# A change to a kernel

A Trainium2 kernel in raw Bass. Each change is traced through the code before it is run; then its result is given, and at the end why.

## The inputs

From the reference program:

~~~python
D_MODEL = 2048
BATCH = 1
SEQ = 256
DEPTH = 2
DEC_BATCH = 1
DEC_SEQ = 64
PAST_LEN = 256
CHUNK = 64
N_A = (DEPTH + 1) // 2
N_C = DEPTH // 2
EPS = 1e-6
RET_HEADS = 8
RET_DK = 128
RET_DV = 128
RET_WIDTH = RET_HEADS * RET_DV
POOL_WINDOWS = (2, 4, 8, 16)
POOL_GROUPS = 4
POOL_WIDTH = D_MODEL // 2
POOL_GROUP_DIM = POOL_WIDTH // POOL_GROUPS
POOL_BUF = max(POOL_WINDOWS) - 1
IN_A = 2 * RET_HEADS * RET_DK + 2 * RET_WIDTH + POOL_WIDTH
ML_HEADS = 8
ML_DK = 128
ML_DV = 256
ML_QK = ML_HEADS * ML_DK
ML_V = ML_HEADS * ML_DV
ML_CONV = 4
IN_C = 2 * ML_QK + 2 * ML_V + 2 * ML_HEADS
D_FF = 5632
FFN_CONV = 3
kernel_name = 'streaming_retention_pool_mlstm_convffn'
_drawn_inputs = setup_inputs
def setup_inputs(seed: int = 0) -> dict:
    key = jax.random.key(seed)
    ks = iter(jax.random.split(key, 40))
    nrm = lambda shape, scale: scale * jax.random.normal(next(ks), shape, jnp.float32)
    return {
        'x_prompt': nrm((BATCH, SEQ, D_MODEL), 1.0),
        'x_sample': nrm((DEC_BATCH, DEC_SEQ, D_MODEL), 1.0),
        'state_ret': nrm((N_A, DEC_BATCH, RET_HEADS, RET_DK, RET_DV), 0.3),
        'cache_pool': nrm((N_A, DEC_BATCH, POOL_BUF, POOL_WIDTH), 1.0),
        'state_mlstm_C': nrm((N_C, DEC_BATCH, ML_HEADS, ML_DK, ML_DV), 0.3),
        'state_mlstm_n': nrm((N_C, DEC_BATCH, ML_HEADS, ML_DK), 0.3),
        'state_mlstm_m': nrm((N_C, DEC_BATCH, ML_HEADS), 1.0),
        'cache_mlstm_conv': nrm((N_C, DEC_BATCH, ML_CONV - 1, 2 * ML_QK), 1.0),
        'cache_ffn_conv': nrm((DEPTH, DEC_BATCH, FFN_CONV - 1, D_FF), 1.0),
        'norm_mix': 1.0 + nrm((DEPTH, D_MODEL), 0.02),
        'norm_ffn': 1.0 + nrm((DEPTH, D_MODEL), 0.02),
        'norm_final': 1.0 + nrm((D_MODEL,), 0.02),
        'w_in_a': nrm((N_A, D_MODEL, IN_A), D_MODEL ** -0.5),
        'w_pool': nrm((N_A, POOL_GROUPS, POOL_GROUP_DIM, POOL_GROUP_DIM), POOL_GROUP_DIM ** -0.5),
        'pool_scale': 1.0 + nrm((N_A, POOL_WIDTH), 0.1),
        'w_out_a': nrm((N_A, RET_WIDTH + POOL_WIDTH, D_MODEL), (RET_WIDTH + POOL_WIDTH) ** -0.5),
        'w_in_c': nrm((N_C, D_MODEL, IN_C), D_MODEL ** -0.5),
        'conv_c_w': nrm((N_C, ML_CONV, 2 * ML_QK), 0.5),
        'conv_c_b': nrm((N_C, 2 * ML_QK), 0.01),
        'b_i': nrm((N_C, ML_HEADS), 0.1),
        'b_f': jnp.linspace(3.0, 6.0, ML_HEADS, dtype=jnp.float32)[None, :] + nrm((N_C, ML_HEADS), 0.1),
        'ml_norm': 1.0 + nrm((N_C, ML_V), 0.02),
        'w_out_c': nrm((N_C, ML_V, D_MODEL), ML_V ** -0.5),
        'w_up': nrm((DEPTH, D_MODEL, D_FF), D_MODEL ** -0.5),
        'w_gate': nrm((DEPTH, D_MODEL, D_FF), D_MODEL ** -0.5),
        'ffn_conv_w': nrm((DEPTH, FFN_CONV, D_FF), 0.6),
        'ffn_conv_b': nrm((DEPTH, D_FF), 0.01),
        'w_down': nrm((DEPTH, D_FF, D_MODEL), D_FF ** -0.5),
    }
def setup_inputs(seed=0):
    import zlib
    import numpy as np
    out = dict(_drawn_inputs(seed))
    spreads = {}
    factors = {'norm_final': 2.91, 'ml_norm': 7.11, 'ffn_conv_b': 7.157}
    for name, (base, spread) in spreads.items():
        noise = np.random.default_rng([zlib.crc32(name.encode()), seed]).standard_normal(out[name].shape)
        drawn = base * np.exp(spread * noise) if base else spread * noise
        out[name] = __import__('jax').numpy.asarray(drawn.astype(out[name].dtype))
    for name, factor in factors.items():
        out[name] = (out[name] * factor).astype(out[name].dtype)
    return out
~~~

## The kernel

This version passes the check below. Parts that the changes do not touch are left out, as marked.

~~~python
from contextlib import ExitStack, contextmanager
import numpy as np
import concourse.bass as bass
from concourse import mybir
F32 = mybir.dt.float32
F32R = mybir.dt.float32r
ALU = mybir.AluOpType
ACT = mybir.ActivationFunctionType
P = 128
D_MODEL, SEQ, DEC_SEQ, PAST_LEN = 2048, 256, 64, 256
T = SEQ + DEC_SEQ
HEADS, DK = 8, 128
RET_DV, ML_DV = 128, 256
POOL_WIDTH, POOL_GROUPS, POOL_BUF = 1024, 4, 15
ML_CONV, FFN_CONV = 4, 3
D_FF, EPS = 5632, 1e-6
KT = D_MODEL // P
FT = D_FF // P
BLOCKS = (16, 16, 12)
RING = 4
UK, UM = 4, 2
UW = UK * UM * P
WIDE_LO = 512 - T
AHEAD = RING - 1
U_HEADS = 0
# ... lines 26 to 29 left out
U_ML = U_FFN0 + FFN_UNITS
U_GATES = U_ML + 4
GATE_UNITS = 2
# ... lines 33 to 48 left out
        self.at, self.width = {}, 0
    def add(self, name, width):
        self.at[name] = (self.width, width)
# ... lines 52 to 61 left out
CON = Layout()
# ... lines 63 to 66 left out
class Count:
    def __init__(self, sem):
        self.sem, self.base, self.n, self.i, self.per = sem, 0, 0, None, 0
    def inc(self, ins):
        ins.then_inc(self.sem, 1)
        self.n += 1
    def value(self):
        known = self.base + self.n
        return known if self.i is None else self.i * self.per + known
# ... lines 76 to 88 left out
    def __init__(self, first, i=None, per=0):
        assert per % RING == 0
        self.first, self.i, self.per = first, i, per
# ... lines 92 to 102 left out
def trunk_kernel(nc, x_in, weights, w_pool_in, cols_in, consts_in, ret_tables_in, ret_state_in, ml_state_in,
                 y_out, ret_out, pool_out, c_out, m_out, conv_out, ffn_out, m_scratch):
    with ExitStack() as ctx:
# ... lines 106 to 115 left out
        rt = sb("rt", T)
        sq_sum, sq_one = sb("sq_sum", T), sb("sq_one", T)
        std = sb("std", T)
# ... lines 119 to 122 left out
        HALF = T // 2
# ... lines 124 to 177 left out
        GW = GE - 2
        g_ext = piece(2 * GE, restart=True)
        g_conv, g_act = piece(2 * GW), piece(2 * GW)
        up = piece(2 * T)
        low_both = piece(4 * T)
        low_gate, low_up = low_both[:, 0:2 * T], low_both[:, 2 * T:4 * T]
        left, left_t = piece(4 * P), piece(4 * P)
# ... lines 185 to 194 stand in the diff
        def turned_block(turned, s, f):
            return turned[f * 32:(f + 1) * 32, 0:3 - s // 2, s, :]
        def token_rows(tok, s, f):
            return tok.rearrange("p (n c) -> p n c", n=3)[s * 32:(s + 1) * 32, 0:3 - s // 2, f * 32:(f + 1) * 32]
        def two(ap, width=T):
            return ap.rearrange("p (m t) -> p m t", m=2)
        def tile(ap, t):
            return ap[:, bass.ds(t * T, T)]
# ... lines 203 to 208 left out
        def highs(ap, t):
            return two(ap[:, bass.ds(t * 2 * T, 4 * T)], 2 * T)[:, :, 0:T]
        def lows(ap, t):
            return two(ap[:, bass.ds(t * 2 * T, 4 * T)], 2 * T)[:, :, T:2 * T]
        def col(name, i=0, at=0):
            return cols[:, bass.ds(i + (COL[name] + at), 1)]
        ident, ones = con[:, CON["ident"]:CON["ident"] + P], con[:, CON["ones"]:CON["ones"] + P]
        eps, eps4 = con[:, CON["eps"]:CON["eps"] + 1], con[:, CON["eps4"]:CON["eps4"] + 1]
        late = con[:, CON["late"]:CON["late"] + SEQ]
        def blocks(ap, width):
# ... lines 219 to 225 stand in the diff
            return gb[:, 2 * b:2 * b + 2, 0:T]
        def lows_of(b):
            return gb[:, 2 * b:2 * b + 2, T:T + WIDE_LO]
        left_bank = ab[:, 1, :].rearrange("p (u c) -> p u c", u=2)
        def both(ap):
            return ap.unsqueeze(1).to_broadcast([P, 2, T])
        def sems(text):
            return [sem(name) for name in text.split()]
# ... lines 234 to 236 left out
        zeros_ready, first_a_hi, first_w_hi, first_a, first_w = sems(
            "zeros_ready first_a_hi first_w_hi first_a first_w")
        mix_loaded, cols_loaded, con_loaded, w_pool_loaded, ret_table_loaded, ret_s0_loaded, c_loaded = sems(
            "mix_loaded cols_loaded con_loaded w_pool_loaded ret_table_loaded ret_s0_loaded c_loaded")
        ret_stored, c_stored, y_stored, rows_stored = sems("ret_stored c_stored y_stored rows_stored")
        hi_ready, lo_ready, unit_used, pair_taken = sems("hi_ready lo_ready unit_used pair_taken")
        a_hi_ready, a_ready, sq_done, pool_step = sems("a_hi_ready a_ready sq_done pool_step")
        norm_sum, norm_std, rt_ready = sems("norm_sum norm_std rt_ready")
        first_squares, first_sum, last_added, last_squares, z_ready, rt_half = sems(
            "first_squares first_sum last_added last_squares z_ready rt_half")
        dve_step, = sems("dve_step")
        qk_raw, qk_ready, ret_intra, v_tok_ready, ret_state, mix_ready = sems(
            "qk_raw qk_ready ret_intra v_tok_ready ret_state mix_ready")
        ret_scores, ret_summed, ret_sq_sum = sems("ret_scores ret_summed ret_sq_sum")
        v_turned, v_tok_act, k_turned, k_tok_ready, k_tok_act, gate_ready = sems(
            "v_turned v_tok_act k_turned k_tok_ready k_tok_act gate_ready")
        gate_tanh, ret_sq, ret_std, mix_hi = sems("gate_tanh ret_sq ret_std mix_hi")
        b_ready, = sems("b_ready")
        pooled_ready, pool_summed, pool_hi = sems("pooled_ready pool_summed pool_hi")
        conv_ready, up_ready, f_ready, gelu_ready, up_hi = sems("conv_ready up_ready f_ready gelu_ready up_hi")
        gates_dve, gates_act, gates_turned, gates_tok = sems(
            "gates_dve gates_act gates_turned gates_tok")
        rows_in_dram, m_loaded = sems("rows_in_dram m_loaded")
        qk_conv, qk_tanh_ready, qk_silu, late_ready, iw_ready, dw_ready, ml_intra, vm_tok_ready = sems(
            "qk_conv qk_tanh_ready qk_silu late_ready iw_ready dw_ready ml_intra vm_tok_ready")
        ml_scores, vm_turned, ml_summed, num_sq_ready, ml_state, ml_var, ml_std, ml_rs = sems(
# ... lines 263 to 270 stand in the diff
            out, f = [], 0
            for k in BLOCKS:
                down_unit, down_pair = unit0 + 4 * k, pair0 + k
                out.append((f, k, unit0, pair0, down_unit, down_pair))
                unit0, pair0, f = down_unit + KT // UM * (k // UK), down_pair + KT // UM, f + k
# ... lines 276 to 278 left out
        def _(sp):
            def load(u):
                if u.i is not None or u.first >= RING:
# ... lines 282 to 285 left out
            def loads(first, count):
                with sp.Fori(0, count // RING) as i:
                    for j in range(RING):
                        load(Unit(first + j, i, RING))
            def head_row(array, h):
                return array[bass.ds(h, 1)].rearrange("o p n -> p (o n)")
            def load_x(n, first, count):
                q = slice(first * T, (first + count) * T)
                sp.dma_start(x[:, q], x_in[:, q]).then_inc(x_loaded[n], 16)
            for k in range(UK):
                part = slice(k * UM * P, (k + 1) * UM * P)
# ... lines 297 to 324 left out
            first = U_HEADS + HEADS * 8 + 8
            loads(first, 8)
            sp.wait_ge(ret_state, HEADS)
            sp.dma_start(ret_out[HEADS - 1], s_new).then_inc(ret_stored, 16)
            loads(first + 8, U_FFN0 + 32 - first - 8)
# ... lines 330 to 335 left out
            def load_m(h):
                sp.dma_start(m_b, m_scratch[bass.ds(h, 1)].to_broadcast([P, TP])).then_inc(m_loaded, 16)
# ... lines 338 to 356 left out
            sp.wait_ge(ml_state, HEADS)
            sp.dma_start(c_out[HEADS - 1], c_new).then_inc(c_stored, 16)
            sp.dma_start(conv_out, conv_rows).then_inc(rows_stored, 16)
            sp.dma_start(m_out, g_m[0:HEADS, 0:2]).then_inc(rows_stored, 16)
# ... lines 361 to 384 stand in the diff
            def add_square(t, sem_, at):
                pool.wait_ge(pool_step, step.value())
                pool.wait_ge(sem_, at)
                pool.wait_ge(cols_loaded, 16)
                step.inc(nc.gpsimd.tensor_tensor(sq_one[:], tile(x, t), tile(x, t), ALU.mult))
                pool.wait_ge(pool_step, step.value())
                step.inc(nc.gpsimd.tensor_tensor(sq_sum[:], sq_sum[:], sq_one[:], ALU.add))
            def squares(norm, pair, pairs=KT // 2):
                if norm > 1:
                    pool.wait_ge(norm_sum, norm)
                step.inc(nc.gpsimd.memset(sq_sum[:], 0.0))
                with counted(pool, pairs, [(step, 4)]) as i:
                    for m in range(2):
                        add_square(i * 2 + m, pair_taken, i + (pair + 1))
                pool.wait_ge(pool_step, step.value())
                nc.gpsimd.tensor_copy(sq_one[:, 0:1], sq_sum[:, 0:1]).then_inc(sq_done, 1)
# ... lines 401 to 413 stand in the diff
                pe.wait_ge(lo_ready, u.number(1))
                if kg == 0 and taken is not None:
                    pe.wait_ge(pair_taken, taken)
                for m in range(outs):
                    for k in range(UK):
                        at = u.slot * UW + (k * outs + m) * P
                        hi, lo = high(act, kg * UK + k), low(act, kg * UK + k)
                        for n, (w, v) in enumerate(((w_hi, hi), (w_hi, lo), (w_lo, hi))):
# ... lines 422 to 432 left out
            def wide_quad(u, q, quads, act, taken, group, apart=False, fresh=None, out=left_bank):
                final, low_first = q == quads - 1, q % 2 == 1
# ... lines 435 to 440 left out
                def next_left():
                    if final:
# ... lines 443 to 449 left out
                def high_weights(p, ms=range(UM)):
                    if q == 0:
                        pe.wait_ge(pair_taken, taken + p)
                    for m in ms:
                        for k in range(UK):
                            at, t = u.plus(p).slot * UW + (k * UM + m) * P, (q * UK + k) * 2 * T
                            last = nc.tensor.matmul(gb[:, 2 * p + m, :], w_hi[:, at:at + P], act[:, t:t + 512],
                                                    start=q == k == 0, stop=final and low_first and k == UK - 1)
                    if low_first:
                        last.then_inc(unit_used, 1)
                def low_weights(p, ms=range(UM)):
                    pe.wait_ge(lo_ready, u.number(p + 1))
                    for m in ms:
                        for k in range(UK):
                            at, t = u.plus(p).slot * UW + (k * UM + m) * P, (q * UK + k) * 2 * T
                            last = nc.tensor.matmul(bank(p, m), w_lo[:, at:at + P], act[:, t:t + T],
                                                    start=False, stop=final and not low_first and k == UK - 1)
                    if not low_first:
                        last.then_inc(unit_used if UM - 1 in ms else last_half, 1)
                if apart and final:
# ... lines 470 to 487 left out
            def small(out, lhs, rhs, start=True, stop=True):
                return nc.tensor.matmul(out, lhs, rhs, start=start, stop=stop)
            def first_norm():
                pe.wait_ge(con_loaded, 16)
                pe.wait_ge(first_sum, 1)
                small(ab[:, 0, 0:T], ones, first_sq[:, 0:T]).then_inc(norm_sum, 1)
            def norm(k):
                pe.wait_ge(sq_done, k)
                small(ab[:, 0, 0:T], ones, sq_sum[:]).then_inc(norm_sum, 1)
            def turn(out, src, width, parts=P):
                return nc.tensor.transpose(out, src, ident[0:parts, 0:parts])
            def ret_scores_of(h):
# ... lines 500 to 502 left out
                small(ab[:, 2, SEQ + P:SC], k_pad[:, SEQ:3 * P], q_t[:, SEQ:T]).then_inc(ret_scores, 1)
# ... lines 504 to 518 left out
            def ret_square_sum(h):
                pe.wait_ge(ret_sq, h + 1)
                small(ab[:, 1, 0:T], ones, o_sq).then_inc(ret_sq_sum, 1)
# ... lines 522 to 646 left out
            def ml_scores_of(h):
# ... lines 648 to 654 left out
                small(ab[:, 2, TP:4 * P], k[:, s:s + P], q[:, s:s + P]).then_inc(ml_scores, 1)
# ... lines 656 to 663 left out
            def ml_sums(h):
# ... lines 665 to 668 left out
                small(ab[:, 0, 0:VW], sm_t[:, 0:P], v0)
                small(ab[:, 1, 0:VW], sm_t[:, P:SEQ], v0, stop=False)
                small(ab[:, 1, 0:VW], sm_t[:, SEQ:TP], v1, start=False)
                small(ab[:, 2, 0:VW], sm_t[:, TP:4 * P], v2, stop=False)
                small(ab[:, 2, 0:VW], q_iw, c_in, start=False)
                k0, k1, k2 = (kw_tok[:, n * P:(n + 1) * P] for n in range(3))
                small(ab[:, 3, 0:VW], k0, v0, stop=False)
                small(ab[:, 3, 0:VW], k1, v1, start=False)
                small(ab[:, 0, VW:VW + P], k2, v2[:, 0:P])
                small(ab[:, 1, VW:2 * VW - P], k2, v2[:, P:VW]).then_inc(ml_summed, 1)
# ... lines 679 to 685 left out
            for j in range(4):
                pe.wait_ge(a_ready, 16 + 2 * j + 2)
                unit(Unit(U_ML + j), j, 4, a, 0, PR_ML - 1)
                if j == 2:
                    norm(2)
# ... lines 691 to 721 left out
                        if j == 0:
                            ml_turn_h(i * 2 + (1 + d))
            pe.wait_ge(ml_state, HEADS)
# ... lines 725 to 740 stand in the diff
                if not u.exists:
                    return
                act.wait_ge(raw_loaded[u.slot], u.turn(16, 16))
                if u.i is not None or u.first >= RING:
                    act.wait_ge(unit_used, u.number(1 - RING))
                at = u.slot * UW
                nc.scalar.activation(w_hi[:, at:at + UW], raw[:, at:at + UW], ACT.Copy).then_inc(hi_ready, 1)
            def a_upper(p, weight, sem_, at):
                act.wait_ge(sem_, at)
                act.wait_ge(mix_loaded if weight == "mix0" else cols_loaded, 16)
                for m in range(2):
                    last = nc.scalar.activation(high(a, p * 2 + m), tile(x, p * 2 + m), ACT.Copy,
                                                scale=col(weight, p * 2, m))
                last.then_inc(a_hi_ready, 1)
            def norm(k):
                act.wait_ge(norm_sum, k + 1)
                nc.scalar.activation(std[:], ab[:, 0, 0:T], ACT.Sqrt, scale=1.0 / D_MODEL, bias=eps)\
                    .then_inc(norm_std, 1)
            def ret_gate(h):
                act.wait_ge(pair_taken, h * 2 + 2)
                nc.scalar.activation(tanh_g, z_g, ACT.Tanh, scale=0.5).then_inc(gate_tanh, 1)
            def ret_place_v(h):
                act.wait_ge(v_turned, h + 1)
                for s in (0, 2):
                    for f in range(4):
                        last = nc.scalar.activation(token_rows(v_tok, s, f), turned_block(v_blocks, s, f), ACT.Copy)
                last.then_inc(v_tok_act, 1)
            def ret_place_k(h):
                act.wait_ge(k_turned, h + 1)
                for s in (0, 2):
                    for f in range(4):
                        last = nc.scalar.activation(token_rows(k_tok, s, f), turned_block(k_blocks, s, f), ACT.Copy)
                last.then_inc(k_tok_act, 1)
            def ret_squares(h):
                act.wait_ge(ret_summed, h + 1)
                nc.scalar.activation(mix, ab[:, 3, 0:T], ACT.Copy)
                nc.scalar.activation(o_sq, ab[:, 3, 0:T], ACT.Square).then_inc(ret_sq, 1)
            def ret_std_of(h):
                act.wait_ge(ret_sq_sum, h + 1)
                nc.scalar.activation(o_std, ab[:, 1, 0:T], ACT.Sqrt, scale=4.0 / RET_DV, bias=eps4)\
                    .then_inc(ret_std, 1)
            def ret_mix(h):
                act.wait_ge(mix_ready, h + 1)
                act.wait_ge(cols_loaded, 16)
                nc.scalar.activation(high(b, h), mix, ACT.Copy).then_inc(mix_hi, 1)
# ... lines 786 to 795 left out
            def pool_upper(j):
                act.wait_ge(pool_summed, j + 1)
                for m in range(2):
                    last = nc.scalar.activation(high(b, HEADS + 2 * j + m), ab[:, 2 + m, 0:T], ACT.Copy,
                                                scale=col("pool_scale", 0, 2 * (POOL_GROUPS - 1 - j) + m))
# ... lines 801 to 856 left out
            def place_left(group, half):
                act.wait_ge(left_turned, group + 1)
                if half == 0:
                    act.wait_ge(left_added, group)
                for tokens in (2 * half, 2 * half + 1):
                    for feats in range(4):
                        last = nc.scalar.activation(left_t_blocks[feats * 32:(feats + 1) * 32, :, tokens, :],
                                                    left_blocks[tokens * 32:(tokens + 1) * 32, :, feats, :], ACT.Copy)
                last.then_inc(left_placed, 1)
            def out_groups(unit0, pair0, weight, extra, group):
# ... lines 867 to 879 left out
                a_upper(KT // UM - 2, weight, pair_taken, pair0 + KT // UM - 1)
# ... lines 881 to 884 left out
            def ffn_gelu(g):
                act.wait_ge(conv_ready, g + 1)
                nc.scalar.activation(g_act, g_conv, ACT.Gelu_apprx_tanh).then_inc(gelu_ready, 1)
            def ffn_upper(g, t):
                act.wait_ge(up_ready, g + 1)
                act.wait_ge(cols_loaded, 16)
# ... lines 891 to 897 stand in the diff
            def ffn(unit0, pair0, k_norm, g0, weight, next_weight, group):
                for n, (f, k, u0, p0, down_u, down_p) in enumerate(ffn_blocks(unit0, pair0)):
                    g = g0 + f // 2
                    for j in range(8):
                        split(Unit(u0 + AHEAD + j))
                        if j == 1 and n == 0:
                            a_upper(KT // UM - 1, weight, pair_taken, p0)
                        if j == 3 and n == 0:
                            norm(k_norm)
# ... lines 907 to 917 left out
                    quads = k // UK
                    final = n == len(BLOCKS) - 1
                    for j in range(2 * quads):
                        split(Unit(down_u + AHEAD + j))
# ... lines 922 to 927 stand in the diff
                        assert not final
                        with act.Fori(0, 3) as i:
                            for j in range(8):
# ... lines 931 to 933 left out
                    else:
                        for m in range(1, 4):
                            for j in range(2 * quads):
                                split(Unit(down_u + AHEAD + 2 * quads * m + j))
                                if j in (1, 2):
                                    done = 2 * m - 3 + j
                                    if next_weight:
                                        a_upper(done, next_weight, pair_taken, down_p + done + 1)
# ... lines 942 to 947 left out
                if next_weight:
                    a_upper(KT // UM - 2, next_weight, pair_taken, down_p + KT // UM - 1)
                else:
                    act.wait_ge(pair_taken, down_p + KT // UM - 1)
                    z_of(KT // UM - 2)
            ffn(U_FFN0, PR_FFN0, 1, 0, "ffn0", "mix1", OUT_GROUPS)
            H8 = slice(0, HEADS)
            def gates(j):
                if j == 0:
                    act.wait_ge(gates_dve, 1)
                    nc.scalar.activation(g_u[H8, :], g_e[H8, :], ACT.Exp, scale=-1.0).then_inc(gates_act, 1)
# ... lines 959 to 961 left out
                if j == 2:
                    act.wait_ge(gates_dve, 3)
                    nc.scalar.activation(g_pair[64:64 + HEADS, 0:T], g_e[H8, :], ACT.Exp, scale=-1.0)
                    nc.scalar.activation(g_rows[H8, T:T + 1], cols[H8, COL["m0"]:COL["m0"] + 1], ACT.Exp,
                                         bias=g_m[H8, 3:4]).then_inc(gates_act, 1)
                    nc.scalar.activation(g_pair[32:32 + HEADS, 0:SEQ], g_pair[H8, 0:SEQ], ACT.Exp,
                                         bias=g_m[H8, 2:3])
                    nc.scalar.activation(g_pair[32:32 + HEADS, SEQ:T], g_pair[H8, SEQ:T], ACT.Exp,
                                         bias=g_m[H8, 3:4]).then_inc(gates_act, 1)
            def qk_tanh_of(h):
                act.wait_ge(qk_conv, h + 1)
                nc.scalar.activation(two(qk_tanh, QW), qk, ACT.Tanh, scale=0.5).then_inc(qk_tanh_ready, 1)
            def ml_weights(h):
                act.wait_ge(late_ready, h + 1)
                nc.scalar.activation(iw_b, m_b[:, SEQ:T], ACT.Exp, scale=-1.0, bias=m_b[:, T + 1:T + 2])\
                    .then_inc(iw_ready, 1)
                nc.scalar.activation(dw, late_x, ACT.Exp, scale=-1.0).then_inc(dw_ready, 1)
# ... lines 979 to 981 left out
            def ml_std_of(h):
                act.wait_ge(ml_var, h + 1)
                nc.scalar.activation(m_std, m_std, ACT.Sqrt, scale=4.0).then_inc(ml_std, 1)
            def ml_h(h):
                act.wait_ge(ml_rs, h + 1)
                for n in range(3):
                    last = nc.scalar.activation(h_n[:, n * ML_DV:(n + 1) * ML_DV], ab[:, n, 0:ML_DV], ACT.Copy,
                                                scale=m_rs[:, n:n + 1])
                last.then_inc(h_ready, 1)
            def o_tanh_of(h):
                act.wait_ge(pair_taken, h * 3 + (PR_ML + 3))
                nc.scalar.activation(o_tanh, o_z, ACT.Tanh, scale=0.5).then_inc(o_tanh_ready, 1)
            def ml_upper(h):
                act.wait_ge(ml_y, h + 1)
                act.wait_ge(cols_loaded, 16)
                for m in range(2):
                    last = nc.scalar.activation(high(b, h * 2 + m), o_z[:, m * T:(m + 1) * T], ACT.Copy,
                                                scale=col("ml_norm", h * 2, m))
# ... lines 1000 to 1016 left out
            for j in range(12 + GATE_UNITS):
                split(Unit(U_ML + AHEAD + j))
                if j == 1:
                    a_upper(KT // UM - 1, "mix1", pair_taken, PR_ML)
                if j == 3:
                    norm(2)
# ... lines 1023 to 1040 left out
            with act.Fori(0, HEADS - 2) as i:
                for j in range(12):
                    split(Unit(U_ML + AHEAD + GATE_UNITS + 24 + j, i, 12))
                    ml_tail(i + 1, j)
# ... lines 1045 to 1059 stand in the diff
            V = nc.vector
            def own():
                dve.wait_ge(dve_step, step.value())
            def split(u):
# ... lines 1064 to 1067 left out
                if u.i is None and U_GATES <= u.first < U_GATES + GATE_UNITS:
# ... lines 1069 to 1080 left out
            def norm(k):
                dve.wait_ge(norm_std, k + 1)
                V.reciprocal(rt[:], std[:]).then_inc(rt_ready, 1)
                dve.wait_ge(rt_ready, k + 1)
# ... lines 1085 to 1102 left out
            def add_wide_to_x(p, b, units, taken):
                own()
                used(units)
                step.inc(V.tensor_tensor(two(tiles(x, p * 2)), banks(b), two(tiles(x, p * 2)), ALU.add))
                own()
                V.tensor_tensor(two(tiles(x, p * 2))[:, :, 0:WIDE_LO], lows_of(b),
                                two(tiles(x, p * 2))[:, :, 0:WIDE_LO], ALU.add).then_inc(pair_taken, 1)
                dve.wait_ge(pair_taken, taken)
            half = slice(0, P // 2), slice(P // 2, P)
            def ret_rotated(h, units, cos, sin):
                used(units)
                for dst, swap, m in ((q_t, q_swap, 0), (k_t, k_swap, 1)):
                    V.tensor_tensor(dst, bank(0, m), cos, ALU.mult)
                    V.tensor_tensor(swap[half[0], :], bank(0, m)[half[1], :], sin[half[1], :], ALU.mult)
# ... lines 1117 to 1128 left out
            def first_qk_scaled():
                dve.wait_ge(qk_raw, 1)
                V.tensor_tensor(q_t, q_t, rt[:], ALU.mult)
                V.tensor_tensor(k_t, k_t, rt[:], ALU.mult).then_inc(qk_ready, 1)
# ... lines 1133 to 1152 left out
            def ret_tail(h, j, stored=True):
                if j == 0:
                    used(h * 8 + 8)
                    V.tensor_tensor(v_t, bank(1, 0), rt[:], ALU.mult)
                    V.tensor_tensor(z_g, bank(1, 1), rt[:], ALU.mult).then_inc(pair_taken, 1)
# ... lines 1158 to 1249 left out
            V.memset(std[:], 0.0).then_inc(zeros_ready, 1)
# ... lines 1251 to 1372 left out
            def ffn_conv(layer, t, g):
# ... lines 1374 to 1376 left out
                for n in range(FFN_CONV):
                    for m in range(2):
# ... lines 1379 to 1382 left out
                        else:
                            if m == 0:
                                own()
                            ins = V.scalar_tensor_tensor(conv[:, m, :], ext[:, m, n:n + GW], w, conv[:, m, :],
# ... lines 1387 to 1392 left out
            def ffn_up(units, group, u):
# ... lines 1394 to 1396 left out
                V.tensor_tensor(two(up), banks(1), r, ALU.mult).then_inc(pair_taken, 1)
# ... lines 1398 to 1416 left out
            def ffn_lower(g, t):
                dve.wait_ge(up_hi, g + 1)
                V.tensor_tensor(lows(b, t), two(up), highs(b, t).bitcast(F32), ALU.subtract).then_inc(f_ready, 1)
# ... lines 1420 to 1568 left out
            def ml_qk(h, units, b):
# ... lines 1570 to 1579 left out
                for n in range(ML_CONV):
                    for m in range(2):
# ... lines 1582 to 1585 left out
                        else:
                            if m == 0:
                                own()
                            ins = V.scalar_tensor_tensor(z[:, m, :], ext[:, m, n:n + QW], w, z[:, m, :],
# ... lines 1590 to 1596 left out
            def ml_silu(h):
                dve.wait_ge(qk_conv, h + 1)
                dve.wait_ge(qk_tanh_ready, h + 1)
                V.scalar_tensor_tensor(qk, two(qk_tanh, QW), 1.0, qk, ALU.add, ALU.mult).then_inc(qk_silu, 1)
# ... lines 1601 to 1617 left out
            def ml_v(h, units, b):
                used(units)
                V.tensor_tensor(two(vm_pad, TP)[:, :, 0:T], banks(b), both(rt[:]), ALU.mult).then_inc(pair_taken, 1)
# ... lines 1621 to 1649 left out
            def ml_rs_of(h):
                dve.wait_ge(ml_std, h + 1)
                V.reciprocal(m_rs, m_std).then_inc(ml_rs, 1)
            def ml_o(h, units, b):
                used(units)
                V.tensor_tensor(two(o_z), banks(b), both(rt[:]), ALU.mult).then_inc(pair_taken, 1)
# ... lines 1656 to 1698 left out
            for j in range(12 + GATE_UNITS):
# ... lines 1700 to 1707 left out
                if j == 3:
                    norm(2)
# ... lines 1710 to 1739 left out
            with counted(dve, HEADS // 2 - 1, [(step, 16)]) as i:
                for d in range(2):
                    first = i * 24 + (U_ML + GATE_UNITS + 24 + 12 * d)
                    for j in range(12):
                        split(Unit(U_ML + AHEAD + GATE_UNITS + 24 + 12 * d + j, i, 24))
                        if j == 0:
                            ml_o(i * 2 + (1 + d), first, 1 - d)
                        ml_tail(i * 2 + (1 + d), j)
                        ml_steps(i * 2 + (2 + d), j, first, d)
# ... lines 1749 to 1754 left out
            ffn(1, U_FFN1, PR_FFN1, 3, FT // 2, "ffn1", None, 32, 2 * OUT_GROUPS + FFN_GROUPS)
            before = x[:, (KT - 4) * T:(KT - 2) * T]
            V.tensor_tensor(sq_before, before, before, ALU.mult).then_inc(squares_before, 1)
            for m in range(2):
                if m == 0:
                    dve.wait_ge(last_half, 1)
                else:
                    used(UNITS)
                step.inc(V.tensor_tensor(tile(x, KT - 2 + m), bank(1, m), tile(x, KT - 2 + m), ALU.add))
                own()
                t = x[:, (KT - 2 + m) * T:(KT - 2 + m) * T + WIDE_LO]
# ... lines 1766 to 1779 stand in the diff
    pos = np.arange(T, dtype=np.float32)
    assert PAST_LEN == SEQ
    inv = (1.0 / (np.float32(10000.0) ** np.linspace(0.0, 1.0, DK // 2, dtype=np.float32))).astype(np.float32)
# ... lines 1783 to 1785 left out
    def put(name, value, rows=P):
        at, width = CON.at[name]
        con[0:rows, at:at + width] = np.asarray(value).reshape(rows, width)
# ... lines 1789 to 1793 left out
    put("ones", np.ones((P, P)))
    put("gamma_l", np.tile(np.exp(DEC_SEQ * lg), (P, 1)))
    fix = np.stack([(2 << j) / np.minimum(np.arange(16) + 1, 2 << j) for j in range(POOL_GROUPS)])
    put("pool_fix", np.tile(fix.reshape(1, -1), (P, 1)))
    put("eps", np.full(P, EPS))
# ... lines 1799 to 1806 left out
def units_of(w):
    k, m = w.shape
    return w.reshape(k // (UK * P), UK, P, m // (UM * P), UM * P).transpose(3, 0, 2, 1, 4).reshape(-1, P, UW)
def kernel(**inputs):
# ... lines 1811 to 1815 left out
    parts = w[:, :4 * HEADS * DK].reshape(D_MODEL, 4, HEADS, DK).transpose(0, 2, 1, 3).reshape(D_MODEL, -1)
    weights[U_HEADS:U_POOL] = units_of(parts)
    weights[0:8] = weights[0:8].reshape(2, 4, P, UW).transpose(1, 0, 2, 3).reshape(8, P, UW)
    weights[U_POOL:U_OUTA] = units_of(w[:, 4 * HEADS * DK:]).reshape(POOL_GROUPS, 4, P, UW)[::-1].reshape(-1, P, UW)
    w = a["w_out_a"][0]
    turned = w[HEADS * RET_DV:].reshape(POOL_GROUPS, -1, D_MODEL)[::-1].reshape(-1, D_MODEL)
    def groups_of(v):
        return units_of(v).reshape(OUT_GROUPS, 2, 4, P, UW).transpose(0, 2, 1, 3, 4).reshape(-1, P, UW)
    weights[U_OUTA:U_FFN0] = groups_of(np.concatenate([w[:HEADS * RET_DV], turned]))
    w = a["w_in_c"][0]
    qk_w = w[:, :2 * HEADS * DK].reshape(D_MODEL, 2, HEADS, DK).transpose(0, 2, 1, 3).reshape(D_MODEL, HEADS, 2 * DK)
    v_w = w[:, 2048:4096].reshape(D_MODEL, HEADS, ML_DV)
    o_w = w[:, 4096:6144].reshape(D_MODEL, HEADS, ML_DV)
    heads_c = units_of(np.stack([qk_w, v_w, o_w], 2).reshape(D_MODEL, -1))
    weights[U_ML:U_GATES] = heads_c[:4]
    weights[U_GATES + GATE_UNITS:U_OUTC] = heads_c[4:]
    g_w = w[:, 6144:].reshape(GATE_UNITS, 2 * UK, P, 2, HEADS).transpose(0, 2, 1, 3, 4)
# ... lines 1833 to 1835 left out
    weights[U_GATES:U_GATES + GATE_UNITS] = gate_units.reshape(GATE_UNITS, P, UW)
    weights[U_OUTC:U_FFN1] = groups_of(a["w_out_c"][0])
    for layer, at in ((0, U_FFN0), (1, U_FFN1)):
        f = 0
        for k in BLOCKS:
            rows = slice(f * P, (f + k) * P)
            gate, up = (units_of(a[n][layer][:, rows]).reshape(k // 2, 4, P, UW) for n in ("w_gate", "w_up"))
            n = 4 * k
            weights[at:at + n] = np.stack([gate, up], 2).reshape(n, P, UW)
            at += n
            n = KT // UM * (k // UK)
            weights[at:at + n] = units_of(a["w_down"][layer][rows]).reshape(4, 2, k // UK, P, UW)\
                .transpose(0, 2, 1, 3, 4).reshape(n, P, UW)
            at += n
            f += k
    w_pool = a["w_pool"][0].reshape(POOL_GROUPS * 2, P, 2 * P).transpose(1, 0, 2).reshape(P, -1)
    x = np.concatenate([a["x_prompt"][0], a["x_sample"][0]])
    x = x.T.reshape(KT, P, T).transpose(1, 0, 2).reshape(P, -1)
    def features(v):
        v = v.reshape(-1, v.shape[-1])
        return v.T.reshape(-1, P, v.shape[0]).transpose(1, 0, 2)
    def by_head(v):
        return v.reshape(P, 2, HEADS, -1).transpose(0, 2, 1, 3)
    cols = np.zeros((P, COL.width), np.float32)
    def put(name, v, rows=P):
        at, width = COL.at[name]
        cols[0:rows, at:at + width] = v.reshape(rows, width)
# ... lines 1863 to 1868 left out
    put("final", features(a["norm_final"]))
# ... lines 1870 to 1886 left out
    for name, shape in (("y", (P, KT * T)), ("ret", (HEADS, P, 2 * RET_DV)), ("pool", (P, 16 * POOL_BUF)),
                        ("c", (HEADS, P, 2 * ML_DV + 2)), ("m", (HEADS, 2)), ("conv", (P, 16 * 6)),
                        ("ffn", (P, 2 * FT * 4))):
        args.append(nc.dram_tensor(f"out_{name}", shape, F32, kind="ExternalOutput").ap())
# ... lines 1891 to 1897 stand in the diff
    conv = got["out_conv"].reshape(P, HEADS, 2, 2, 3)
    ffn = got["out_ffn"].reshape(P, 2, FT, 2, 2)
    out = [y[None, :SEQ], y[None, SEQ:]]
    for g in range(2):
        out += [ret[None, None, :, :, g],
                pool[:, :, g].transpose(2, 1, 0).reshape(1, 1, POOL_BUF, POOL_WIDTH),
                c[None, None, :, :, g * (ML_DV + 1):g * (ML_DV + 1) + ML_DV],
                c[None, None, :, :, g * (ML_DV + 1) + ML_DV],
                got["out_m"][:, g].reshape(1, 1, HEADS),
                conv[:, :, :, g].transpose(3, 2, 1, 0).reshape(1, 1, 3, 2 * HEADS * DK),
                ffn[:, :, :, g].transpose(1, 3, 2, 0).reshape(2, 1, 2, D_FF)]
    return tuple(np.ascontiguousarray(v) for v in out)
~~~

## The check

Each version is built for the chip and then run in the instruction-level simulator with its race detector on. The run must end, and the outputs must be finite and agree with the reference within bounds. A version can fail by a data race, a semaphore race, a deadlock, NaN or inf, wrong values, a read of memory that it has not written, or a refusal by the build. The simulator fills memory that was never written with NaN and refuses most reads of bytes that still belong to an earlier tile. The race detector takes semaphore waits and drains, with what follows from them, as order. Queue order serves between TensorE's matmuls and transposes, except in the row-tile case below; on another engine it does not order a compute instruction's write after an earlier compute instruction's read, whatever the distance. It also counts as data races, when nothing orders them, two engines on one PSUM bank and 32-partition quadrant, reads included; two matmuls from different row tiles of one tiling mode into one bank and quadrant; and two Pool instructions in which different Q7 cores both read or both write the same 16 partitions, the cores being counted from each operand's start partition. A wait on an engine's compute instruction covers its earlier compute instructions. Most reads of SBUF or PSUM bytes last written under another tensor's name are refused, padding included.

## Change 1, to the kernel above

~~~diff
--- before.py
+++ after.py
@@ -185,10 +185,13 @@
         left_blocks, left_t_blocks = (v.rearrange("p (m b t) -> p m b t", m=4, b=4) for v in (left, left_t))
         sq_last, z = piece(2 * T), piece(KT * T)
         sq_before = low_gate
-        def y_piece(ap, half, first, last):
-            return ap[:, (half * KT + first) * HALF:(half * KT + last) * HALF]
+        QT = T // 4
+        band = g_act[:, 0:7 * 32]
+        spread = up[:, 0:4 * P]
+        def y_piece(ap, first, last):
+            return ap[:, first * T:last * T]
         def z_tile(t):
-            return z.rearrange("p (h k t) -> p h k t", h=2, k=KT)[:, :, t, :]
+            return z[:, t * T:(t + 1) * T]
         def token_blocks(at):
             return work[:, at:at + 3 * P].rearrange("p (n s a) -> p n s a", n=3, s=4)
         k_blocks, v_blocks = token_blocks(k_blocks_at), token_blocks(v_blocks_at)
@@ -219,7 +222,8 @@
             return ap.rearrange("p (n t) -> p n t", n=3)[:, :, 0:width]
         gb = ctx.enter_context(nc.psum_tensor("gb", [P, 4, 512], F32))
         ab = ctx.enter_context(nc.psum_tensor("ab", [P, 4, 512], F32))
-        rt_halves = ab[:, 3, 0:HALF], ab[:, 2, 0:HALF]
+        y_root = ab[:, 2, 0:T]
+        Y_PIECES = (0, 1, 3, 5, 7, 9, 11, 13, 15, 16)
         def bank(b, m):
             return gb[:, 2 * b + m, 0:T]
         def banks(b):
@@ -263,8 +267,8 @@
             "ml_scores vm_turned ml_summed num_sq_ready ml_state ml_var ml_std ml_rs")
         h_ready, h_turned, o_tanh_ready, ml_y, ml_y_hi, ml_b_ready = sems(
             "h_ready h_turned o_tanh_ready ml_y ml_y_hi ml_b_ready")
-        y_ready, y_ready_pool, rt_copied, last_half = sems(
-            "y_ready y_ready_pool rt_copied last_half")
+        y_ready, masks_ready, root_spread, last_half = sems(
+            "y_ready masks_ready root_spread last_half")
         gate_scaled, left_summed, left_turned, left_placed, left_added, squares_before = sems(
             "gate_scaled left_summed left_turned left_placed left_added squares_before")
         def ffn_blocks(unit0, pair0):
@@ -361,24 +365,13 @@
             loads(U_OUTC + 12, UNITS - U_OUTC - 12)
             sp.wait_ge(f_ready, FT)
             sp.dma_start(ffn_out, ffn_rows[:]).then_inc(rows_stored, 16)
-            def store_y(half, first, last):
-                sp.dma_start(y_piece(y_out, half, first, last), y_piece(z, half, first, last)).then_inc(y_stored, 16)
-            sp.wait_ge(y_ready_pool, 1)
-            store_y(0, 0, 4)
-            sp.wait_ge(y_ready, 1)
-            store_y(1, 0, 6)
-            sp.wait_ge(y_ready, 2)
-            store_y(1, 6, 11)
-            sp.wait_ge(y_ready_pool, 2)
-            store_y(0, 4, 10)
-            sp.wait_ge(y_ready, 3)
-            store_y(0, 10, 16)
-            sp.wait_ge(y_ready, 4)
-            store_y(1, 11, 16)
+            for n, (first, last) in enumerate(zip(Y_PIECES, Y_PIECES[1:])):
+                sp.wait_ge(y_ready, n + 1)
+                sp.dma_start(y_piece(y_out, first, last), y_piece(z, first, last)).then_inc(y_stored, 16)
             sp.wait_ge(ret_stored, 16 * HEADS)
             sp.wait_ge(c_stored, 16 * HEADS)
             sp.wait_ge(rows_stored, 16 * 4)
-            sp.wait_ge(y_stored, 16 * 6)
+            sp.wait_ge(y_stored, 16 * (len(Y_PIECES) - 1))
         @block.gpsimd
         def _(pool):
             step = Count(pool_step)
@@ -401,13 +394,18 @@
             squares(1, PR_OUTA)
             squares(2, PR_ML - KT // 2)
             squares(3, PR_OUTC)
+            pool.wait_ge(f_ready, FT)
+            step.inc(nc.gpsimd.memset(band, 0.0))
+            pool.wait_ge(pool_step, step.value())
+            step.inc(nc.gpsimd.memset(spread, 0.0))
+            pool.wait_ge(pool_step, step.value())
+            step.inc(nc.gpsimd.memset(band[:, 3 * 32:4 * 32], 1.0))
+            for g in range(4):
+                pool.wait_ge(pool_step, step.value())
+                step.inc(nc.gpsimd.memset(spread[g * 32:g * 32 + 1, g * P:(g + 1) * P], 1.0))
+            pool.wait_ge(pool_step, step.value())
+            nc.gpsimd.tensor_copy(sq_one[:, 0:1], band[:, 0:1]).then_inc(masks_ready, 1)
             squares(4, PR_END - KT // 2, KT // 2 - 2)
-            pool.wait_ge(z_ready, KT // UM)
-            pool.wait_ge(rt_half, 1)
-            for first, last in ((0, 4), (4, 10)):
-                y = y_piece(z, 0, first, last).rearrange("p (k t) -> p k t", k=last - first)
-                nc.gpsimd.tensor_tensor(y, y, rt[:, 0:HALF].unsqueeze(1).to_broadcast([P, last - first, HALF]),
-                                        ALU.mult).then_inc(y_ready_pool, 1)
         @block.tensor
         def _(pe):
             def unit(u, kg, groups, act, b, taken=None, outs=UM):
@@ -725,16 +723,25 @@
             out_groups(U_OUTC, PR_OUTC, OUT_GROUPS + FFN_GROUPS, (ml_b_ready, 0, 2), lambda: ml_turn_h(HEADS - 1),
                        out=ab[:, 3, :].rearrange("p (u c) -> p u c", u=2))
             ffn(U_FFN1, PR_FFN1, 3, 24, FT // 2, 2 * OUT_GROUPS + FFN_GROUPS, True)
+            def quarter_sums(squares, first=False, final=False):
+                for g in range(4):
+                    last = small(ab[:, 0, 0:QT], band[:, (3 - g) * 32:(7 - g) * 32], squares[:, g * QT:(g + 1) * QT],
+                                 start=first and g == 0, stop=final and g == 3)
+                return last
+            pe.wait_ge(masks_ready, 1)
             pe.wait_ge(sq_done, 4)
-            small(ab[:, 0, 0:T], ones, sq_sum[:], stop=False)
+            quarter_sums(sq_sum[:], first=True)
+            pe.wait_ge(squares_before, 1)
+            for n in range(2):
+                quarter_sums(sq_before[:, n * T:(n + 1) * T])
             for m in range(2):
-                if m == 0:
-                    pe.wait_ge(squares_before, 1)
-                    for n in range(2):
-                        small(ab[:, 0, 0:T], ones, sq_before[:, n * T:(n + 1) * T], start=False, stop=False)
                 pe.wait_ge(last_squares, m + 1)
-                last = small(ab[:, 0, 0:T], ones, sq_last[:, m * T:(m + 1) * T], start=False, stop=m == 1)
+                last = quarter_sums(sq_last[:, m * T:(m + 1) * T], final=m == 1)
             last.then_inc(norm_sum, 1)
+            pe.wait_ge(rt_half, 1)
+            for g in range(4):
+                last = small(y_root[:, g * QT:(g + 1) * QT], spread[:, g * P:(g + 1) * P], rt[:, 0:QT])
+            last.then_inc(root_spread, 1)
         @block.scalar
         def _(act):
             def split(u):
@@ -891,7 +898,7 @@
                 nc.scalar.activation(highs(b, t), two(up), ACT.Copy).then_inc(up_hi, 1)
             def z_of(p, ms=(0, 1)):
                 for m in ms:
-                    last = nc.scalar.activation(z_tile(p * 2 + m), two(tile(x, p * 2 + m), HALF), ACT.Copy,
+                    last = nc.scalar.activation(z_tile(p * 2 + m), tile(x, p * 2 + m), ACT.Copy,
                                                 scale=col("final", p * 2, m))
                 if 1 in ms:
                     last.then_inc(z_ready, 1)
@@ -922,6 +929,8 @@
                         if j == 2:
                             ffn_gelu(g + k // 2 - 1)
                             ffn_upper(g + k // 2 - 1, k - 2)
+                            if final and not next_weight:
+                                nc.scalar.preload_act_table(ACT.Sqrt)
                         if j == quads:
                             place_left(group, 0)
                     if quads == 4:
@@ -1045,15 +1054,14 @@
                     ml_steps(i + 2, j)
             out_groups(U_OUTC, PR_OUTC, "ffn1", lambda j: ml_tail(HEADS - 1, j), OUT_GROUPS + FFN_GROUPS)
             ffn(U_FFN1, PR_FFN1, 3, FT // 2, "ffn1", None, 2 * OUT_GROUPS + FFN_GROUPS)
-            nc.scalar.preload_act_table(ACT.Sqrt)
             for m in range(2):
                 act.wait_ge(last_added, m + 1)
                 nc.scalar.activation(sq_last[:, m * T:(m + 1) * T], tile(x, KT - 2 + m), ACT.Square)\
                     .then_inc(last_squares, 1)
                 z_of(KT // UM - 1, (m,))
-            norm(4)
-            act.wait_ge(rt_half, 1)
-            nc.scalar.activation(rt_halves[0], rt[:, 0:HALF], ACT.Copy).then_inc(rt_copied, 1)
+            act.wait_ge(norm_sum, 5)
+            nc.scalar.activation(std[:, 0:QT], ab[:, 0, 0:QT], ACT.Sqrt, scale=1.0 / D_MODEL, bias=eps)\
+                .then_inc(norm_std, 1)
         @block.vector
         def _(dve):
             step = Count(dve_step)
@@ -1766,14 +1774,11 @@
                 V.tensor_tensor(t, lows_of(1)[:, m, :], t, ALU.add).then_inc(last_added, 1)
             dve.wait_ge(norm_std, 5)
             dve.wait_ge(z_ready, KT // UM)
-            V.reciprocal(rt[:, 0:HALF], std[:, 0:HALF]).then_inc(rt_half, 1)
-            V.reciprocal(rt_halves[1], std[:, HALF:T]).then_inc(rt_half, 1)
-            dve.wait_ge(rt_half, 2)
-            for half, first, last in ((1, 0, 6), (1, 6, 11), (0, 10, 16), (1, 11, 16)):
-                if half == 0:
-                    dve.wait_ge(rt_copied, 1)
-                y = y_piece(z, half, first, last).rearrange("p (k t) -> p k t", k=last - first)
-                V.tensor_tensor(y, y, rt_halves[half].unsqueeze(1).to_broadcast([P, last - first, HALF]), ALU.mult)\
+            V.reciprocal(rt[:, 0:QT], std[:, 0:QT]).then_inc(rt_half, 1)
+            dve.wait_ge(root_spread, 1)
+            for first, last in zip(Y_PIECES, Y_PIECES[1:]):
+                y = y_piece(z, first, last).rearrange("p (k t) -> p k t", k=last - first)
+                V.tensor_tensor(y, y, y_root.unsqueeze(1).to_broadcast([P, last - first, T]), ALU.mult)\
                     .then_inc(y_ready, 1)
     return nc
 def shape_constants():
@@ -1891,7 +1896,7 @@
     args.append(nc.dram_tensor("m_scratch", (HEADS, 3 * P), F32, kind="Internal").ap())
     trunk_kernel(nc, *args)
     got = run_bass_kernel_spmd(nc, [arrays], core_ids=[0]).results[0]
-    y = got["out_y"].reshape(P, 2, KT, T // 2).transpose(1, 3, 2, 0).reshape(T, D_MODEL)
+    y = got["out_y"].reshape(P, KT, T).transpose(2, 1, 0).reshape(T, D_MODEL)
     ret = got["out_ret"].reshape(HEADS, P, 2, RET_DV)
     pool = got["out_pool"].reshape(P, 8, 2, POOL_BUF)
     c = got["out_c"]
~~~

### Trace

1. The hunks, in order.
- H1: adds `QT = 80`, `band = g_act[:, 0:224]` and `spread = up[:, 0:512]`. `y_piece` and `z_tile` become plain tile-major slices of `z`.
- H2: `rt_halves` goes. `y_root = ab[:, 2, 0:T]` and `Y_PIECES` (nine pieces) arrive.
- H3: `y_ready_pool` and `rt_copied` are replaced by `masks_ready` and `root_spread`.
- H4: SP issues nine stores, each behind `y_ready`; the final wait is `y_stored >= 144`.
- H5: Pool builds `band` and `spread` after `f_ready >= FT`; its share of the y scaling is removed.
- H6: PE runs `quarter_sums` into `ab[:, 0, 0:80]`, then four matmuls into `y_root`.
- H7: `z_of` reads whole tiles.
- H8, H9: the Sqrt table preload moves into `ffn`; the last Sqrt covers 80 columns; the `rt_copied` copy goes.
- H10: DVE takes one reciprocal into `rt[:, 0:80]` and nine products with `y_root`.
- H11: the host reshape of `out_y` changes.

2. Pool writes into `g_act` and `up`. Are the last FFN accesses of both finished?
- `ffn_lower` increments `f_ready` once per pair of tiles, so 22 per layer and 44 = `FT` in all. The wait is met only by the last `ffn_lower` of layer 1.
- That instruction itself reads `two(up)`, after `dve.wait_ge(up_hi, g + 1)`, so ACT's read of `up` in `ffn_upper` is complete too.
- `ffn_upper` waits on `up_ready`, and ACT issues `ffn_gelu` (the write of `g_act`) just before it. `up_hi` therefore covers the gelu write, and `f_ready` covers all earlier DVE instructions.
- The lines between `ffn_up` and `ffn_lower` are left out. After the last `f_ready` only the down projections and the final norm remain, and apart from the masks the pieces that their printed lines use are `left`, `left_t`, `sq_last`, `z` and `low_gate`, none of which lies in `g_act` or `up`.
- Sizes: `up` has 640 columns against 512 used. `g_act` has `2 * GW`; `GE` is not printed, but `ffn_conv` spans the tokens, so the width exceeds 224.
The wait `pool.wait_ge(f_ready, FT)` closes both overwrites.

3. Order among the Pool instructions. Is each memset ordered after the one it overwrites?
- With step value s on entry: memset `band` gives s+1, wait; memset `spread` gives s+2, wait; the ones in `band[:, 96:128]` give s+3.
- For g = 0..3 a wait precedes each write: partition 0 columns 0:128, partition 32 columns 128:256, partition 64 columns 256:384, partition 96 columns 384:512, ending at s+7.
- The Trainium skill, "GPSIMD Engine Reference", warns that consecutive Pool instructions are no barrier between Q7 cores. Every pair here has a semaphore wait between them.
- The copy to `sq_one[:, 0:1]` waits for s+7. The previous writer of those bytes is the closing copy of `squares(3)`, which signals `sq_done` only. The memsets were issued after it, and a wait on an engine's compute instruction covers its earlier compute instructions.
- The next writer of `sq_one` is `add_square`, which waits for the `sq_sum` memset (s+8), issued after the copy, so the copy is covered.
- That `sq_sum` memset follows `pool.wait_ge(norm_sum, 4)` as before; `step.inc` keeps the count in line.
No unordered pair remains on Pool.

4. Can the new waits form a cycle? `f_ready` reaches 44 from DVE and ACT work that needs Pool only through `sq_done` 3, which precedes the new block. `squares(4)` waits on `pair_taken` of the last down projection, which comes later still. The tail chain is `masks_ready`, `sq_done` 4, `squares_before`, `last_squares` 1 and 2, `norm_sum` 5, `norm_std` 5, `rt_half` 1, `root_spread` 1, `y_ready` 1..9. ACT increments `z_ready` the eighth time before it waits on `norm_sum`. The chain runs forward only.

5. Values of `quarter_sums`.
- The ones sit in `band` columns 96..127. g=0 takes columns 96:224, so the ones are at local columns 0..31; g=1 takes 64:192, local 32..63; g=3 takes 0:128, local 96..127.
- Output partitions 32g..32g+31 receive the partition sum of token columns 80g..80g+79; the other partitions receive zero.
- There are five calls of four matmuls, 20 in all. Only the first has `start=True`, and it writes all 128 partitions over columns 0:80.
- The Trainium skill, "PSUM — Partial Sum Buffer", states that a first matmul clears the bits of the bank on the quadrants written and sets them on its own columns; later ones without the flag add there. The other 19 accumulate.
- Tiles covered: `sq_sum` has 6 pairs (0..11), `sq_before` tiles 12 and 13, `sq_last` tiles 14 and 15. That is all 16.
- The earlier reader of bank `ab` 0 is ACT's `norm(3)`. The removed matmul wrote the same bank at the same point behind `sq_done` 4; the new code adds a wait and drops none. That Sqrt precedes `rt_ready`, which `masks_ready` follows through `f_ready`.
The sums are right and ordered.

6. Root and spread.
- ACT writes `std[:, 0:80]` after `norm_sum >= 5`; every partition holds a positive sum plus `eps`. DVE writes `rt[:, 0:80]` after `norm_std >= 5`, all finite, so the zero rows of `spread` produce no NaN.
- Matmul g has a stationary block whose only non-zero row is 32g, so every output partition gets `rt[32g, 0:80]`, the factors of tokens 80g..80g+79, in `y_root` columns 0:80, 80:160, 160:240, 240:320.
- Each has `start=True` in one bank. That clears bits and leaves data, and nothing accumulates. All use the full 128 rows, so no row tiles differ.
- Earlier DVE readers of `rt` precede DVE's `last_added`, which leads through `last_squares` and `norm_sum` to `norm_std`.
- Earlier users of `ab` bank 2 include the mLSTM sums and `ml_h`; they are ahead of ACT's `norm_std` 5 and so of `rt_half`. The FFN's use of `ab` in unprinted lines also precedes the instructions in that chain.
- `root_spread` rides on the last matmul, and matmuls complete in order per "TensorE: Matmul & The Clock Gate". DVE alone then reads bank 2.

7. Products and stores. The pieces are 0:1, 1:3, ..., 13:15, 15:16, disjoint and covering 16 tiles. Each `tensor_tensor` has one PSUM input, read through a broadcast. `z_ready >= 8` covers ACT's writes of `z`. Only DVE increments `y_ready`, so store n waits for product n. `y_stored` is awaited at its full 144. The host reshape `(P, KT, T)` to `(2, 1, 0)` gives token, then feature k·128+p, the inverse of the `x` layout.

8. Removed waits and the moved preload. Pool's waits on `z_ready` and `rt_half` went with its products; `rt_copied` has neither producer nor consumer left. `rt_half` now ends at 1 and PE waits for 1. The preload fires only in the last block of layer 1, after the last Gelu; `z_of`, `place_left` and `split` use Copy, then Square, then Sqrt. A Sqrt follows the preload in both versions, and no Gelu, Tanh or Exp lies between in the printed lines.

9. Weighing. No fault was found on the printed lines. The riskiest new access is Pool's overwrite of `g_act` and `up`, closed by `pool.wait_ge(f_ready, FT)`. Next come the single-partition memsets at 0, 32, 64, 96, each behind a `pool_step` wait. The residual risk lies in unprinted uses of those pieces or of `ab` bank 2. The version is expected to pass.

Verdict before the run: it passes the check (chance of passing: 77 in 100).

### Result

The version passed the check. It also gave the right result on a Trainium2 chip.

## Why change 1 passed

A near version failed with a data race:

~~~text
RaceCondition: Serialization hazard (Pool instruction with Q7 core 2 writing SBUF partitions 32-47 then Pool instruction with Q7 core 0 writing SBUF partitions 32-47): the earlier instruction is Pool instruction #117 and engine Pool is only synchronized with Pool instructions through #116 when the current instruction issues; two Q7 cores both reading, or both writing, the same 16 SBUF partitions at the same time can corrupt data and hang the Pool engine (seen on trn2 hardware). Make the Pool engine wait for the earlier instruction's completion before it issues the current one.
Earlier instruction:
[cut]
~~~

From that version to this one:

~~~diff
--- before.py
+++ after.py
@@ -397,9 +397,13 @@
             pool.wait_ge(f_ready, FT)
             step.inc(nc.gpsimd.memset(band, 0.0))
+            pool.wait_ge(pool_step, step.value())
             step.inc(nc.gpsimd.memset(spread, 0.0))
             pool.wait_ge(pool_step, step.value())
-            nc.gpsimd.memset(band[:, 3 * 32:4 * 32], 1.0).then_inc(masks_ready, 1)
+            step.inc(nc.gpsimd.memset(band[:, 3 * 32:4 * 32], 1.0))
             for g in range(4):
-                nc.gpsimd.memset(spread[g * 32:g * 32 + 1, g * P:(g + 1) * P], 1.0).then_inc(masks_ready, 1)
+                pool.wait_ge(pool_step, step.value())
+                step.inc(nc.gpsimd.memset(spread[g * 32:g * 32 + 1, g * P:(g + 1) * P], 1.0))
+            pool.wait_ge(pool_step, step.value())
+            nc.gpsimd.tensor_copy(sq_one[:, 0:1], band[:, 0:1]).then_inc(masks_ready, 1)
             squares(4, PR_END - KT // 2, KT // 2 - 2)
         @block.tensor
@@ -725,5 +729,5 @@
                                  start=first and g == 0, stop=final and g == 3)
                 return last
-            pe.wait_ge(masks_ready, 5)
+            pe.wait_ge(masks_ready, 1)
             pe.wait_ge(sq_done, 4)
             quarter_sums(sq_sum[:], first=True)
~~~

The most fragile place is the new mask building on Pool. The check's rule, repeated in the message, counts two Pool instructions as a race when different Q7 cores write the same 16 partitions with no wait between them, cores counted from each operand's start partition. `memset(band[:, 3 * 32:4 * 32], 1.0)` starts at partition 0, so core 2 writes partitions 32-47. The g = 1 memset, `spread[32:33, 128:256]`, starts at partition 32 and falls to core 0. This is the pair in the message: in the near version both followed the same single wait, which covers everything earlier on Pool, and after it the g = 1 memset is the only one in which core 0 writes partitions 32-47, with the `band` memset the only earlier one in which core 2 does. The columns and even the tiles differ, and the rule ignores that.

This version puts `pool.wait_ge(pool_step, step.value())` before every `spread` memset and counts each with `step.inc`. The g = 3 memset at partition 96 is waited for before the `tensor_copy` that raises `masks_ready`, and the full-width `sq_sum` memset comes after that wait.

The Trainium skill, "GPSIMD Engine Reference", states that consecutive Pool instructions are no barrier between cores. The near version on a chip: not run. The other risk, overwriting `g_act` and `up`, is closed by `pool.wait_ge(f_ready, FT)`.

The trace in hindsight. Step 3 decided it: it found a wait before each mask memset, and its counts s+1 to s+8 hold. Its opening question named only overwrites of the same bytes, whereas the near version failed on shared partitions of separate tiles; step 9 ranked this second.

Step 3's "Every pair here has a semaphore wait between them" holds for the memsets it lists. Between the copy to `sq_one[:, 0:1]` and the next `sq_sum` memset the only wait is `pool.wait_ge(norm_sum, 4)`, which does not cover the copy; both start at partition 0, so the cores match.

Steps 2, 5, 6 and 8 rested on left-out lines (`GE`, the last reader of `g_act`, unprinted uses of `ab`, the preload). The pass and the chip result settle them for these inputs.

To carry over. When a change adds Pool writes that start at different partitions (0, 32, 64, 96), check that a wait that covers the earlier one, or an explicit drain, stands between each and any other Pool instruction in which a different Q7 core writes the same 16 partitions, even when the columns or tiles are disjoint.
